# A change to a kernel

A Trainium2 kernel in Tile for eight cores. Each change is traced through the code before it is run; then its result is given, and at the end why.

## The inputs

From the reference program:

~~~python
D_MODEL = 2048
BATCH = 1
SEQ = 256
DEPTH = 1
CHUNK = 64
WINDOW = 128
WINDOW_CHUNKS = WINDOW // CHUNK
ATTN_WIDTH = D_MODEL // 2
ATTN_HEAD_DIM = 64
ATTN_HEADS = ATTN_WIDTH // ATTN_HEAD_DIM
ATTN_KV_HEADS = max(1, ATTN_HEADS // 8)
ATTN_KV_WIDTH = ATTN_KV_HEADS * ATTN_HEAD_DIM
RET_WIDTH = D_MODEL - ATTN_WIDTH
RET_HEADS = 4
RET_HEAD_DIM = RET_WIDTH // RET_HEADS
D_MIX = ATTN_WIDTH + RET_WIDTH
D_FF = ((8 * D_MODEL // 3 + 255) // 256) * 256
ROPE_BASE = 10000.0
EPS = 1e-6
IN_SPLITS = (ATTN_WIDTH, ATTN_KV_WIDTH, ATTN_KV_WIDTH, RET_WIDTH, RET_WIDTH, RET_WIDTH, RET_WIDTH)
D_IN = sum(IN_SPLITS)
kernel_name = 'hybrid_swa_sink_retention_macaron'
_drawn_inputs = setup_float32
def setup_float32(seed: int = 0) -> dict:
    key = jax.random.key(0)
    ks = jax.random.split(key, 16)
    def normal(k, shape, scale):
        return jax.random.normal(k, shape, jnp.float32) * scale
    return {
        'x': normal(ks[0], (BATCH, SEQ, D_MODEL), 1.0),
        'norm_ffn1_w': 1.0 + normal(ks[1], (DEPTH, D_MODEL), 0.02),
        'ffn1_w_gate': normal(ks[2], (DEPTH, D_MODEL, D_FF), D_MODEL ** -0.5),
        'ffn1_w_up': normal(ks[3], (DEPTH, D_MODEL, D_FF), D_MODEL ** -0.5),
        'ffn1_w_down': normal(ks[4], (DEPTH, D_FF, D_MODEL), D_FF ** -0.5),
        'norm_mix_w': 1.0 + normal(ks[5], (DEPTH, D_MODEL), 0.02),
        'w_in': normal(ks[6], (DEPTH, D_MODEL, D_IN), D_MODEL ** -0.5),
        'attn_sinks': normal(ks[7], (DEPTH, ATTN_HEADS), 1.0),
        'ret_gn_w': 1.0 + normal(ks[8], (DEPTH, RET_WIDTH), 0.02),
        'w_out': normal(ks[9], (DEPTH, D_MIX, D_MODEL), D_MIX ** -0.5),
        'norm_ffn2_w': 1.0 + normal(ks[10], (DEPTH, D_MODEL), 0.02),
        'ffn2_w_gate': normal(ks[11], (DEPTH, D_MODEL, D_FF), D_MODEL ** -0.5),
        'ffn2_w_up': normal(ks[12], (DEPTH, D_MODEL, D_FF), D_MODEL ** -0.5),
        'ffn2_w_down': normal(ks[13], (DEPTH, D_FF, D_MODEL), D_FF ** -0.5),
        'norm_final_w': 1.0 + normal(ks[14], (D_MODEL,), 0.02),
    }
def setup_float32(seed=0):
    import zlib
    import numpy as np
    out = dict(_drawn_inputs(seed))
    spreads = {}
    factors = {'norm_ffn1_w': 5.322,
     'norm_mix_w': 3.399,
     'attn_sinks': 171.817,
     'ret_gn_w': 64.432,
     'norm_ffn2_w': 32.869,
     'norm_final_w': 21.64}
    for name, (base, spread) in spreads.items():
        noise = np.random.default_rng([zlib.crc32(name.encode()), seed]).standard_normal(out[name].shape)
        drawn = base * np.exp(spread * noise) if base else spread * noise
        out[name] = __import__('jax').numpy.asarray(drawn.astype(out[name].dtype))
    for name, factor in factors.items():
        out[name] = (out[name] * factor).astype(out[name].dtype)
    return out
def setup_inputs():
    return {k: jnp.asarray(v).astype(jnp.bfloat16) for k, v in setup_float32(0).items()}
~~~

## The kernel

This version passes the check below. Parts that the changes do not touch are left out, as marked.

~~~python
import numpy as np
import ml_dtypes
import concourse.bass as bass
import concourse.tile as tile
from concourse import mybir
from concourse.replica_groups import get_hbm_peer
from contextlib import ExitStack
BF = mybir.dt.bfloat16
F32 = mybir.dt.float32
ACTF = mybir.ActivationFunctionType
ALU = mybir.AluOpType
AX = mybir.AxisListType
ET = mybir.EngineType
GRP = [list(range(8))]
D = 2048
KT = 16
EPS = 1e-6
def input_shard_spec():
    c8 = ("core_a", "core_b", "hbm")
    return {
        "ffn1_w_gate": (None, None, c8),
        "ffn1_w_up": (None, None, c8),
        "ffn1_w_down": (None, c8, None),
        "ffn2_w_gate": (None, None, c8),
        "ffn2_w_up": (None, None, c8),
        "ffn2_w_down": (None, c8, None),
    }
def _tables():
    s = np.arange(256, dtype=np.float64)
    inv = 10000.0 ** (-np.arange(0, 256, 2, dtype=np.float64) / 256.0)
    ang = inv[:, None] * s[None, :]
    trig = np.stack([np.cos(ang), np.sin(ang)], axis=1).astype(np.float32)
    gam = 1.0 - 2.0 ** (-5.0 - np.arange(4, dtype=np.float64))
    m = np.arange(128)[:, None]
# ... lines 35 to 47 left out
    e8[:8, 1] = (i[None, :] % 8 == np.arange(8)[:, None])
    small = np.concatenate([ident, sel.reshape(128, 64), e8.reshape(128, 256)], axis=1).astype(ml_dtypes.bfloat16)
    perm = (i[:, None] == (i[None, :] % 8) * 16 + i[None, :] // 8)
    same_q = (i[:, None] // 8 == i[None, :] // 8)
    sel16 = (i[:, None] % 16 == np.arange(16)[None, :])
    identf = np.eye(128)
    sums = np.concatenate([same_p, same_q, 2.0 * perm, identf, sel16], axis=1).astype(ml_dtypes.bfloat16)
    return trig.reshape(128, 2, 2, 128).transpose(0, 2, 1, 3).reshape(128, 512).copy(), dec.reshape(4, 128, 256), sums, small
def kernel(tc, ins, outs):
# ... lines 57 to 63 left out
    with ExitStack() as es:
        cst = es.enter_context(tc.tile_pool(name="cst", bufs=1))
        wp = es.enter_context(tc.tile_pool(name="wp", bufs=1))
        act = es.enter_context(tc.tile_pool(name="act", bufs=1))
        wk = es.enter_context(tc.tile_pool(name="wk", bufs=3))
        ps = es.enter_context(tc.tile_pool(name="ps", bufs=1, space=bass.MemoryType.PSUM))
        NB = {"gu": 5, "dn": 2, "ex": 1}
        def bank(tag, dtype=F32, shape=(128, 512), name=None):
            return ps.tile(list(shape), dtype, name=name or tag, tag=tag, bufs=NB[tag])
        es.enter_context(tc.manual_schedule(engines={ET.PE, ET.DVE, ET.Activation, ET.Pool, ET.SP}))
        paced = []
        def wload(out, in_, pace=0, after=None):
            i = nc.sync.dma_start(out=out, in_=in_)
            if after is None and pace and len(paced) >= pace:
                after = paced[-pace]
            if after is not None:
                tc.add_manual_dep(i.ins, after.ins.name,
                                  mybir.DependencyInfo(mybir.DependencyClass.Sync, mybir.DependencyReason.DATA),
                                  reason="bounded weight queue")
            paced.append(i)
            return i
        x = ins["x"][0]
        small = cst.tile([128, 448], BF, name="small")
        xin = [wk.tile([128, D], BF, name=f"xin{h}", tag="big4", bufs=5) for h in range(2)]
        nw3s = {0: cst.tile([16, 128], BF, name="nw3"), 16: cst.tile([32, 128], BF, name="nw2")}
# ... lines 89 to 91 left out
        onesb = cst.tile([128, 128], BF, name="onesb")
        nc.gpsimd.memset(onesb[:], 1.0)
        ident_t = cst.tile([128, 128], BF, name="ident")
        nc.gpsimd.affine_select(out=ident_t[:], in_=onesb[:], pattern=[[-1, 128]], compare_op=ALU.is_equal,
                                fill=0.0, base=0, channel_multiplier=1)
        ident = ident_t[:]
        sel = small[:, 128:192].rearrange("p (a c) -> p a c", a=2)
        e8 = [small[0:8, 192:320], small[0:8, 320:448]]
        def gu_weights(pref, pace, hook=None):
# ... lines 101 to 103 left out
            for s in range(8):
                t = wp.tile([128, 2, 2, 704], BF, name=f"wgu{s}", tag=f"wgu{s}")
# ... lines 106 to 117 left out
        def dn_weights(pref, pace):
            dn = ins[pref + "_w_down"][0]
            wd = []
            wdt = wp.tile([128, 2, 512], BF, name="wdt", tag="wdt")
            for q in range(4):
                t = wp.tile([128, 5, 512], BF, name=f"wd{q}", tag=f"wd{q}")
# ... lines 124 to 134 left out
        def hook1(s):
            if s == 0:
                for c in (0, 1024):
                    nc.sync.dma_start(out=xin[1][:, c:c + 1024], in_=x[128:256, c:c + 1024])
            if s == 7:
                nc.sync.dma_start(out=small[:], in_=small_d[:, :])
            if s == 1:
                for j, nm in enumerate(("norm_mix_w", "norm_ffn2_w")):
                    nc.sync.dma_start(out=nw3s[16][j * 16:16 + j * 16, :], in_=ins[nm].rearrange("o (k p) -> (o k) p", p=128))
# ... lines 144 to 148 left out
        samep_b = cst.tile([128, 528], BF, name="samep_b")
        nc.sync.dma_start(out=samep_b[:], in_=samep_d[:, :])
        samep = cst.tile([128, 528], F32, name="samep")
        identf, sel16 = samep[:, 384:512], samep[:, 512:528]
        nws = cst.tile([8, 256], BF, name="nws")
        nc.sync.dma_start(out=nws[:], in_=ins["norm_final_w"].rearrange("(g c) -> g c", c=256))
        trig = cst.tile([128, 2, 256], F32, name="trig")
        def load_trig(h):
            nc.sync.dma_start(out=trig[:, :, h * 128:h * 128 + 128],
                              in_=trig_d[:, :].rearrange("p (h a s) -> p h a s", h=2, a=2)[:, h])
        load_trig(0)
        dec = cst.tile([128, 2, 128], F32, name="dec")
        nc.sync.dma_start(out=dec[:], in_=dec_d[bass.ds(hd, 1), :, :].rearrange("o p (a s) -> (o p) a s", a=2))
        gnw = cst.tile([128, 128], BF, name="gnw")
        nc.sync.dma_start(out=gnw[:], in_=ins["ret_gn_w"][0, bass.ds(pid * 128, 128)].partition_broadcast(128))
        snk = cst.tile([128, 2], BF, name="snk")
        nc.sync.dma_start(out=snk[:], in_=ins["attn_sinks"][0, bass.ds(pid * 2, 2)].partition_broadcast(128))
        xo = [cst.tile([128, 256], BF, name=f"xo{h}") for h in range(2)]
        for h in range(2):
            nc.sync.dma_start(out=xo[h][:], in_=x[bass.ds(pid * 16 + h * 128, 16), :].rearrange("p (g c) -> g p c", c=256))
        win = wp.tile([128, KT, 704], BF, name="win")
# ... lines 170 to 172 left out
        def load_win(lo, src, n, kk, step, after=None):
            wload(win[:, kk:kk + step, lo:lo + n], wi[:, kk:kk + step, bass.ds(src, n)], 4, after)
# ... lines 175 to 180 left out
        def load2(s, a, after=None):
            if a == 0:
                S2.append(wp.tile([128, 2, 2, 704], BF, name=f"wgu{s}", tag=f"wgu{s}"))
            wload(S2[s][:, :, a, :], (g2, u2)[a][:, 2 * s:2 * s + 2, :], 3, after)
        zer = cst.tile([128, 128], BF, name="zer")
        nc.vector.memset(zer[:], 0.0)
        ones = cst.tile([128, 128], F32, name="ones")
        nc.vector.memset(ones[:], 1.0)
        eighth = cst.tile([128, 128], F32, name="eighth")
        nc.vector.memset(eighth[:], 0.125)
        mhalf = cst.tile([128, 16], F32, name="mhalf")
        nc.vector.memset(mhalf[:], -0.5)
        qind = cst.tile([128, 128], BF, name="qind")
        kmask = cst.tile([128, 128], BF, name="kmask")
        nc.gpsimd.memset(qind[:], 0.0)
        nc.gpsimd.memset(kmask[:], 0.0)
        nc.gpsimd.memset(qind[:, 0:64], 1.0)
        nc.gpsimd.memset(kmask[:, 64:128], -1e30)
        selq = cst.tile([128, 8, 128], BF, name="selq")
        nc.gpsimd.memset(selq[:], 0.0)
        def rsqrt(out, v):
            nc.gpsimd.tensor_tensor(out=out, in0=v, in1=mhalf[:, 0:v.shape[1]], op=ALU.pow)
        rs_buf = [act.tile([128, D], BF, name=f"rs{h}") for h in range(2)]
        ag_buf = [act.tile([128, 8, 16, KT], BF, name=f"ag{h}") for h in range(2)]
        st_buf = [act.tile([128, 8, 6], F32, name=f"st{h}") for h in range(2)]
        rb_buf = [act.tile([128, 8, 16], F32, name=f"rb{h}") for h in range(2)]
        sw1 = act.tile([128, 2, 576], BF, name="sw1")
        rot_buf = [act.tile([128, 2, 256], BF, name="rot0")[:], sw1[:, :, 0:256]]
        vg_buf = [act.tile([128, 2, 320], BF, name="vg0")[:], sw1[:, :, 256:576]]
        rf_buf = act.tile([128, 8], F32, name="rf")
# ... lines 211 to 213 left out
        def gather(dst, src, pattern, kind):
            sem = sems.pop()
            n = cc.remote_dma_broadcast_einops(dst, src, remote_sem=sem, **{kind: pattern})
            cc.wait_inc(sem, n, acquire=[dst])
        def swap(buf, src=None):
            sem = sems.pop()
            for arm in tc.SwitchCoreId([ET.Pool], n=128):
                peer = get_hbm_peer(arm.pa)
                mine = buf[:, arm.logical % 2, :]
                cc.remote_dma(mine, mine if src is None else src, remote_sem=sem, pid=peer.peer_pid,
                              routing_id=peer.peer_routing_id, dma_engine_mask=peer.peer_dma_mask)
            cc.wait_inc(sem, 16, acquire=[buf[:, :, :]])
        mm = nc.tensor.matmul
        aw = cst.tile([128, 1], F32, name="aw")
        nc.scalar.activation(aw[:], mhalf[:, 0:1], ACTF.Square)
        warm = bank("ex")
        for i in range(24):
            mm(warm[:, 0:128], lhsT=zer[:], rhs=zer[:], start=True, stop=True)
        w1t = cst.tile([128, 16], F32, name="w1t")
        w2t = cst.tile([128, 32], F32, name="w2t")
        def norm_cols(dst, a, b, tag="ex"):
            pnw = bank(tag, BF, (128, b - a), "pnw")
            nc.tensor.transpose(pnw[:], nw3s[a][:], ident[0:b - a, 0:b - a])
            nc.vector.tensor_copy(dst[:], pnw[:])
        warm = bank("ex")
        hT1 = [wk.tile([128, KT, 128], BF, name=f"hT1{h}", tag="big4", bufs=5) for h in range(2)]
        rbc = [cst.tile([128, 128], F32, name=f"rbc{h}") for h in range(2)]
        ssq = cst.tile([128, 2], F32, name="ssq1")
        def xpose_t(h, k4, tag):
            pt = bank(tag, BF, (128, 4, 128), "pt")
            for j in range(4):
                k = k4 * 4 + j
                nc.tensor.transpose(pt[:, j, :], xin[h][:, k * 128:(k + 1) * 128], ident)
            return pt
        def xpose_e(h, k4, pt):
            if k4 != 2:
                nc.vector.tensor_tensor(out=hT1[h][:, k4 * 4:k4 * 4 + 4, :], in0=pt[:],
                                        in1=w1t[:, k4 * 4:k4 * 4 + 4].unsqueeze(2).to_broadcast([128, 4, 128]), op=ALU.mult)
            else:
                for j in range(4):
                    k = k4 * 4 + j
                    nc.scalar.activation(hT1[h][:, k, :], pt[:, j, :], ACTF.Copy, scale=w1t[:, k:k + 1])
        def rms1_sq(h):
            junk = wk.tile([128, D], BF, name="junk", tag="big4", bufs=5)
            nc.scalar.activation(junk[:], xin[h][:], ACTF.Square, accum_out=ssq[:, h:h + 1])
        def rms1(h):
            v = wk.tile([128, 1], F32, name="v1")
            nc.vector.tensor_scalar(v[:], ssq[:, h:h + 1], 1.0 / D, EPS, ALU.mult, ALU.add)
            r = wk.tile([128, 1], F32, name="r1")
            rsqrt(r[:], v[:])
            dg = wk.tile([128, 128], F32, name="dg", tag="dg", bufs=2)
            nc.vector.tensor_scalar_mul(dg[:], ident, r[:])
            return dg
        def rms1_mm(h, dg):
            pr = bank("ex")
            mm(pr[:, 0:128], lhsT=ones[:], rhs=dg[:], start=True, stop=True)
            nc.scalar.copy(rbc[h][:], pr[:, 0:128])
        nwb = cst.tile([128, 2, 256], F32, name="nwb")
        def norm_w():
            pw = bank("ex")
            for j in range(2):
                mm(pw[:, j * 256:j * 256 + 256], lhsT=e8[j], rhs=nws[:], start=True, stop=True)
            nc.scalar.copy(nwb[:].rearrange("p j c -> p (j c)"), pw[:])
        def tail_copy(slabs, wgt, s):
            nc.vector.tensor_copy(wgt[:, 2 * s:2 * s + 2, :].rearrange("p k (a c) -> p k a c", a=2), slabs[s][:, :, :, 640:704])
        def pair_mm(pt, slabs, rhs, b, k, st, sp):
            t = slabs[k // 2]
            n = 2 if b < 2 else 1
            for j in range(n):
                c = (2 * b + j) * 128
                for gu in range(2):
                    o = (2 * j + gu) * 128
                    mm(pt[:, o:o + 128], lhsT=t[:, k % 2, gu, c:c + 128], rhs=rhs(k),
                       start=st and j == 0 and gu == 0, stop=sp and j == n - 1 and gu == 1)
        def tail_mm(pt, wgt, rhs, k, sp):
            mm(pt[:, 256:384], lhsT=wgt[:, k, :], rhs=rhs(k), start=False, stop=sp)
        def ev_scale(pt, b, rb):
            w = 512 if b < 2 else 384
            sc = wk.tile([128, 4, 128], F32, name="sc", tag="m1", bufs=3)
            nc.vector.tensor_tensor(out=sc[:, 0:w // 128, :], in0=pt[:, 0:w].rearrange("p (a t) -> p a t", t=128),
                                    in1=rb[:].unsqueeze(1).to_broadcast([128, w // 128, 128]), op=ALU.mult)
            return sc[:].rearrange("p a t -> p (a t)")
        def ev_silu(src, b):
            n = 2 if b < 2 else 1
            sg = wk.tile([128, 2, 128], F32, name="sg", tag="sg", bufs=3)
# ... lines 299 to 301 left out
            if b == 2:
                s5 = wk.tile([64, 128], F32, name="s5", tag="s5", bufs=1)
                u5 = wk.tile([64, 128], F32, name="u5", tag="u5", bufs=1)
# ... lines 305 to 308 left out
        def ev_mul(hid, b, r):
            n = 2 if b < 2 else 1
            sg, v, s5, u5 = r
            nc.vector.tensor_tensor(out=hid[:, 2 * b:2 * b + n, :], in0=sg[:, 0:n, :], in1=v[:, :, 1, :], op=ALU.mult)
            if b == 2:
                nc.vector.tensor_tensor(out=hid[0:64, 5, :], in0=s5[:], in1=u5[:], op=ALU.mult)
                nc.vector.tensor_tensor(out=hid[64:128, 5, :], in0=s5[:], in1=u5[:], op=ALU.mult)
        def gu_evac(pts, hid, bs, rb):
            pend = []
            for pt, b in zip(pts, bs):
                src = ev_scale(pt, b, rb) if rb is not None else pt[:]
                pend.append((b, ev_silu(src, b)))
                if len(pend) > 1:
                    ev_mul(hid, *pend.pop(0))
            for t in pend:
                ev_mul(hid, *t)
        class Down:
            def __init__(self, hid, wd, wdt, tags=("dn", "dn")):
                self.hid, self.wd, self.wdt, self.tags = hid, wd, wdt, tags
                self.send = wk.tile([128, D], BF, name="send", tag="big4", bufs=5)
                self.p = {}
            def main(self, q, t0, t1):
                if t0 == 0:
                    self.p[q] = bank(self.tags[q // 2])
                for t in range(t0, t1):
                    mm(self.p[q][:], lhsT=self.hid[:, t, :], rhs=self.wd[q][:, t, :], start=t == 0, stop=False)
            def tails(self, pair, mid=None):
                for b in range(2):
                    q = pair * 2 + b
                    mm(self.p[q][:], lhsT=self.hid[b * 64:b * 64 + 64, 5, :], rhs=self.wdt[b * 64:b * 64 + 64, pair, :], start=False, stop=True)
                if mid is not None:
                    mid()
# ... lines 341 to 347 left out
            def last_main(self, q):
                b = q % 2
                p = [bank(t) for t in ("ex", "dn")] if b else [bank("gu"), bank("gu")]
                for t in range(5):
                    for a in range(2):
                        mm(p[a][:, 0:256], lhsT=self.hid[:, t, :], rhs=self.wd[q][:, t, a * 256:a * 256 + 256], start=t == 0, stop=False)
                for a in range(2):
                    mm(p[a][:, 0:256], lhsT=self.hid[b * 64:b * 64 + 64, 5, :], rhs=self.wdt[b * 64:b * 64 + 64, 1, a * 256:a * 256 + 256], start=False, stop=True)
                o = q * 512
                nc.vector.tensor_copy(self.send[:, o:o + 256], p[0][:, 0:256])
                nc.scalar.copy(self.send[:, o + 256:o + 512], p[1][:, 0:256])
            def pair(self, pair):
                for b in range(2):
                    self.main(pair * 2 + b, 0, 5)
                self.tails(pair)
        xres = [xo[0], xo[1]]
        class Exch:
            def __init__(self, l, h, scale):
                self.l, self.h, self.scale = l, h, scale
                self.tag = "ex" if l == 0 and h == 0 else "dn"
            def send(self, snd, part, n=1024):
                a = part * n
                gather(rs_buf[self.h][:, a:a + n], snd[:, a:a + n], "R (S p) f -> S (R p) f", "rearrange")
            def resid_q(self):
                self.p = bank("gu")
                mm(self.p[:, 0:256], lhsT=samep[:, 256:384], rhs=xres[self.h][:], start=True, stop=False)
            def select_q(self, gs):
                for g in gs:
                    mm(self.p[:, 0:256], lhsT=selq[:, g, :], rhs=rs_buf[self.h][:, g * 256:(g + 1) * 256], start=False, stop=g == 7)
            def select(self, part):
                if part == 0:
                    self.p = bank("ex")
                for a in range(2):
                    for j in (2 * part, 2 * part + 1):
                        g = 2 * j + a
                        mm(self.p[32 * j:32 * j + 32, 0:256], lhsT=sel[:, a, :], rhs=rs_buf[self.h][:, g * 256:(g + 1) * 256],
                           start=a == 0, stop=a == 1)
                if part == 1:
                    self.resid()
            def resid(self):
                self.xn = xn = act.tile([128, 256], F32, name=f"xn{self.l}{self.h}", tag=f"xn{self.h}", bufs=2)
                nc.vector.scalar_tensor_tensor(out=xn[:], in0=self.p[:, 0:256], scalar=self.scale, in1=xres[self.h][:], op0=ALU.mult, op1=ALU.add)
                xres[self.h] = xn
                sq = wk.tile([128, 256], BF, name="sq", tag="sq", bufs=1)
                self.s = wk.tile([128, 1], F32, name="s")
                nc.scalar.activation(sq[:], xn[:], ACTF.Square, accum_out=self.s[:])
            def trans(self):
                p = bank("ex", F32, (128, 2, 128), "ptr")
                for j in range(2):
                    nc.tensor.transpose(p[:, j, :], self.xn[:, j * 128:(j + 1) * 128], identf)
                ho = wk.tile([128, 16, 8, 2], BF, name="ho", tag="ho", bufs=2)
                w = w2t[:, 16 * self.l:16 * self.l + 16].rearrange("p (g j) -> p j g", j=2)
                self.ho_i = nc.vector.tensor_tensor(out=ho[:].rearrange("p t g j -> p j g t"), in0=p[:].rearrange("p j (g t) -> p j g t", t=16),
                                                    in1=w.unsqueeze(3).to_broadcast([128, 2, 8, 16]), op=ALU.mult)
                gather(ag_buf[self.h][:].rearrange("p r t k -> p r (t k)"), ho[:].rearrange("p t g j -> p (t g j)"), "R p f -> S p R f", "repeat")
            def stats(self):
                p2 = bank(self.tag)
                mm(p2[:, 0:1], lhsT=samep[:, 0:128], rhs=self.s[:], start=True, stop=True)
                v = wk.tile([128, 1], F32, name="v")
                nc.vector.tensor_scalar(v[:], p2[:, 0:1], 1.0 / D, EPS, ALU.mult, ALU.add)
                r = wk.tile([128, 1], F32, name="r")
                rsqrt(r[:], v[:])
                self.ss = wk.tile([128, 16], F32, name="ss")
                nc.gpsimd.tensor_tensor(out=self.ss[:], in0=sel16, in1=r[:].to_broadcast([128, 16]), op=ALU.mult)
            def spread(self):
                p3 = bank(self.tag)
                mm(p3[:, 0:16], lhsT=eighth[:], rhs=self.ss[:], start=True, stop=True)
                r16 = wk.tile([128, 16], F32, name="r16")
                self.r16_i = nc.scalar.copy(r16[:], p3[:, 0:16])
                gather(rb_buf[self.h][:], r16[:], "R p f -> S p R f", "repeat")
            def fstats(self):
                p2 = bank("ex")
                mm(p2[:, 0:1], lhsT=samep[:, self.h * 128:(self.h + 1) * 128], rhs=self.s[:], start=True, stop=True)
                v = wk.tile([128, 1], F32, name="v")
                nc.vector.tensor_scalar(v[:], p2[:, 0:1], 1.0 / D, EPS, ALU.mult, ALU.add)
                self.r = wk.tile([128, 1], F32, name="r")
                rsqrt(self.r[:], v[:])
            def finish_a(self):
                hn = wk.tile([128, 256], BF, name="hn", tag="hn", bufs=1)
                nc.vector.scalar_tensor_tensor(out=hn[:], in0=self.xn[:], scalar=self.r[:], in1=nwb[:, 0, :], op0=ALU.mult, op1=ALU.mult)
                gather(ag_buf[0][:].rearrange("p r t k -> p r (t k)"), hn[:], "R p f -> S p R f", "repeat")
            def store_a(self):
                for g in range(8):
                    nc.sync.dma_start(
                        out=outs[0][0, 0:128, g * 256:(g + 1) * 256].rearrange("(r p) c -> p r c", p=16),
                        in_=ag_buf[0][g * 16:(g + 1) * 16, :, :, :].rearrange("p r t k -> p r (t k)"))
            def finish_b(self):
                hn = wk.tile([128, 256], BF, name="hn", tag="hn", bufs=1)
                sq = wk.tile([128, 256], BF, name="sq", tag="sq", bufs=1)
                self.s = wk.tile([128, 1], F32, name="s")
                nc.vector.scalar_tensor_tensor(out=hn[:], in0=self.p[:, 0:256], scalar=0.5, in1=nwb[:, 1, :], op0=ALU.mult, op1=ALU.mult)
                nc.scalar.activation(sq[:], self.p[:, 0:256], ACTF.Square, scale=0.5, accum_out=self.s[:])
                gather(ag_buf[1][:].rearrange("p r t k -> p r (t k)"), hn[:], "R p f -> S p R f", "repeat")
                self.fstats()
                gather(rf_buf[:], self.r[:], "R p f -> S p (R f)", "repeat")
            def store_b(self):
                yo = wk.tile([128, 8, 256], BF, name="yo", tag="big4", bufs=5)
                for r in range(8):
                    src = ag_buf[1][:, r, :, :].rearrange("p t k -> p (t k)")
                    if r in (2, 5):
                        nc.scalar.activation(yo[:, r, :], src, ACTF.Copy, scale=rf_buf[:, r:r + 1])
                    else:
                        nc.vector.tensor_scalar_mul(yo[:, r, :], src, rf_buf[:, r:r + 1])
                    if r in (1, 4, 7):
                        r0 = r - 2 if r > 1 else 0
                        nc.sync.dma_start(
                            out=outs[0][0, 128 + r0 * 16:128 + (r + 1) * 16, :].rearrange("(r p) (g c) -> (p g) r c", p=16, c=256),
                            in_=yo[:, r0:r + 1, :])
        def hrhs(h):
            v = ag_buf[h][:].rearrange("p r t k -> p (r t) k")
            return lambda k: v[:, :, k]
        rhs1 = [lambda k, h=h: hT1[h][:, k, :] for h in range(2)]
        wgt1 = wp.tile([128, KT, 128], BF, name="wgt", tag="wgt")
        pts = [xpose_t(0, k4, "dn") for k4 in range(2)]
        norm_cols(w1t, 0, 16, "gu")
        pts += [xpose_t(0, k4, "gu") for k4 in (2, 3)]
        for k4 in range(4):
            xpose_e(0, k4, pts[k4])
        warm = bank("ex")
        for i in range(8):
            mm(warm[:, 0:128], lhsT=zer[:], rhs=zer[:], start=True, stop=True)
        pA = [bank("gu") for _ in range(3)]
        pB = None
        hidA = wk.tile([128, 6, 128], BF, name="hid", tag="hid", bufs=2)
        hidB = wk.tile([128, 6, 128], BF, name="hid", tag="hid", bufs=2)
        kb = 0
        def b01(k):
            for b in range(2):
                pair_mm(pB[b], S1, rhs1[1], b, k, k == 0, k == KT - 1)
        nfill = (2, 2, 2, 1, 2, 1, 1, 1)
        for s in range(8):
            if s >= 1:
                tail_copy(S1, wgt1, s - 1)
            for k in (2 * s, 2 * s + 1):
                for b in range(3):
                    pair_mm(pA[b], S1, rhs1[0], b, k, k == 0, False if b == 2 else k == KT - 1)
            if s == 0:
                for k4 in range(3):
                    xpose_e(1, k4, xpose_t(1, k4, "dn" if k4 < 2 else "ex"))
                pB = [bank("gu") for _ in range(2)]
            if s >= 1:
                for k in (2 * s - 2, 2 * s - 1):
                    tail_mm(pA[2], wgt1, rhs1[0], k, False)
            if s == 2:
                dgA = rms1(0)
                rms1_sq(1)
            if s == 4:
                rms1_mm(0, dgA)
                dgB = rms1(1)
            if s == 6:
                rms1_mm(1, dgB)
                norm_cols(w2t, 16, 48, "dn")
            for _ in range(nfill[s]):
                b01(kb)
                kb += 1
            if s == 0:
                xpose_e(1, 3, xpose_t(1, 3, "dn"))
                rms1_sq(0)
        tail_copy(S1, wgt1, 7)
        b01(kb)
        kb += 1
        for k in (14, 15):
            tail_mm(pA[2], wgt1, rhs1[0], k, k == 15)
        gu_evac(pA, hidA, range(3), rbc[0])
        while kb < KT:
            b01(kb)
            kb += 1
        gu_evac(pB, hidB, range(2), rbc[1])
        dA = Down(hidA, wd1, wdt1)
        eA, eB = Exch(0, 0, 0.5), Exch(0, 1, 0.5)
        dA.pair(0)
        eA.send(dA.send, 0)
        nc.gpsimd.tensor_copy(samep[:], samep_b[:])
        for g in range(8):
            nc.gpsimd.tensor_copy(selq[:, g, g::8], small[:, 128:144])
        pB2 = bank("gu")
        def b2(k):
            pair_mm(pB2, S1, rhs1[1], 2, k, k == 0, False)
            tail_mm(pB2, wgt1, rhs1[1], k, k == KT - 1)
        for k in range(0, 6):
            b2(k)
        dA.pair(1)
        eA.send(dA.send, 1)
        for k in range(6, KT):
            b2(k)
        gu_evac([pB2], hidB, [2], rbc[1])
        dB = Down(hidB, wd1, wdt1, ("dn", "gu"))
        dB.main(0, 0, 4)
        dB.main(1, 0, 4)
        eA.select(0)
        eA.select(1)
        dB.main(2, 0, 2)
        eA.trans()
        dB.main(2, 2, 4)
        dB.main(0, 4, 5)
        dB.main(1, 4, 5)
        dB.tails(0)
        eB.send(dB.send, 0)
        load_win(*segs[3], 8, 4, dB.ev_i)
        eA.stats()
        dB.main(3, 0, 4)
        dB.main(2, 4, 5)
        dB.main(3, 4, 5)
        dB.tails(1, eA.spread)
        eB.send(dB.send, 1)
        load_win(*segs[3], 12, 4, dB.ev_i)
        wout = wp.tile([128, 2, D], BF, name="wout")
        def load_wout(i, after=None):
            j, c = i // 2, i % 2 * 1024
            wload(wout[:, j, c:c + 1024], ins["w_out"][0, bass.ds(pid * 128 + j * 1024, 128), c:c + 1024], 3, after)
        load_wout(0)
        load_wout(1)
        hm = [hrhs(0), hrhs(1)]
        rbv = [rb_buf[h][:].rearrange("p r t -> p (r t)") for h in range(2)]
        kc = act.tile([128, 256], BF, name="kc")
        vr = act.tile([128, 64], BF, name="vr")
        snk8 = cst.tile([128, 2], BF, name="snk8")
        class Mix:
            def __init__(self, h):
                self.h, self.nb = h, h + 1
            def rqk(self, j, k0=0, k1=KT):
                h = self.h
                if j == 0 and k0 == 0:
                    self.pb = bank("gu")
                c = 128 + 128 * j
                for k in range(k0, k1):
                    mm(self.pb[:, j * 128:(j + 1) * 128], lhsT=win[:, k, c:c + 128], rhs=hm[h](k), start=k == 0, stop=k == KT - 1)
            def decs(self):
                h, nb = self.h, self.nb
                self.dr = wk.tile([128, 2, 128], F32, name="dr", tag="tg", bufs=2)
                nc.vector.tensor_tensor(out=self.dr[:, 0:nb, :], in0=dec[:, 0:nb, :], in1=rbv[h].unsqueeze(1).to_broadcast([128, nb, 128]), op=ALU.mult)
            def rot_send(self):
                h = self.h
                m1 = wk.tile([128, 2, 128], F32, name="m1", tag="sg", bufs=3)
                m2 = wk.tile([128, 2, 128], F32, name="m2", tag="sg", bufs=3)
                pbv = self.pb[:, 0:256].rearrange("p (a t) -> p a t", t=128)
                cs = trig[:, 0, h * 128:(h + 1) * 128].unsqueeze(1).to_broadcast([128, 2, 128])
                sn = trig[:, 1, h * 128:(h + 1) * 128].unsqueeze(1).to_broadcast([128, 2, 128])
                nc.vector.tensor_tensor(out=m1[:], in0=pbv, in1=cs, op=ALU.mult)
                nc.vector.tensor_tensor(out=m2[:], in0=pbv, in1=sn, op=ALU.mult)
                self.rot = rot_buf[h]
                own = [rot_buf[h][:, bass.ds(par, 1), j * 128:j * 128 + 128] for j in range(2)]
                nc.vector.tensor_tensor(out=own[0], in0=m1[:, 0:1, :], in1=m2[:, 1:2, :], op=ALU.subtract)
                self.own_i = nc.vector.tensor_tensor(out=own[1], in0=m2[:, 0:1, :], in1=m1[:, 1:2, :], op=ALU.add)
            def rot_swap(self):
                swap(self.rot)
            def rcol(self):
                h = self.h
                prc = bank("dn")
                mm(prc[:, 0:1], lhsT=rbv[h][0:1, :], rhs=ones[0:1, 0:1], start=True, stop=True)
                self.rc = rc = wk.tile([128, 2], F32, name="rc")
                nc.vector.tensor_copy(rc[:, 0:1], prc[:, 0:1])
                nc.vector.tensor_scalar_mul(rc[:, 1:2], prc[:, 0:1], 0.5)
            def vg(self, k0=0, k1=KT):
                h = self.h
                if k0 == 0:
                    self.pc = bank("gu")
                for k in range(k0, k1):
                    self.vgmm_i = mm(self.pc[:, 0:320], lhsT=hm[h](k), rhs=win[:, k, 384:704], start=k == 0, stop=k == KT - 1)
            def vg_send(self):
                self.vg_i = nc.vector.tensor_scalar_mul(vg_buf[self.h][:, bass.ds(par, 1), :], self.pc[:, 0:320].unsqueeze(1), self.rc[:, 0:1])
                swap(sw1 if self.h else vg_buf[0])
            def kx(self):
                h = self.h
                kd = wk.tile([128, 2, 64], BF, name="kd", tag="kd", bufs=2)
                nc.scalar.copy(kd[:], vg_buf[h][:, 1, 256:320].unsqueeze(1).to_broadcast([128, 2, 64]))
                pK = bank("ex", BF, (128, 128), "pK")
                nc.tensor.transpose(pK[:], kd[:].rearrange("p a c -> p (a c)"), ident)
                nc.vector.tensor_copy(kc[:, h * 128:(h + 1) * 128], pK[:])
            def vr_evac(self):
                self.vt = act.tile([128, 128], BF, name=f"vt{self.h}")
                nc.scalar.copy(self.vt[:], vg_buf[self.h][:, 0, bass.ds(par * 128, 128)])
            def va_evac(self):
                h = self.h
                self.va = act.tile([128, 64], BF, name=f"va{h}")
                nc.scalar.copy(self.va[:], vg_buf[h][:, 0, 256:320])
                src = self.va[64:128, :] if h == 0 else self.va[0:64, :]
                nc.gpsimd.tensor_copy(vr[h * 64:h * 64 + 64, :], src)
            def vgg_t(self):
                self.th = wk.tile([128, 128], F32, name="th", tag="th", bufs=1)
                nc.scalar.activation(self.th[:], vg_buf[self.h][:, 1, bass.ds(par * 128, 128)], ACTF.Tanh, scale=0.5)
            def vgg_m(self):
                h, th = self.h, self.th
                g = vg_buf[h][:, 1, bass.ds(par * 128, 128)]
                sl = wk.tile([128, 128], F32, name="sl", tag="sl", bufs=1)
                nc.vector.scalar_tensor_tensor(out=sl[:], in0=th[:], scalar=1.0, in1=g, op0=ALU.add, op1=ALU.mult)
                self.gg = act.tile([128, 128], F32, name=f"gg{h}")
                nc.vector.scalar_tensor_tensor(out=self.gg[:], in0=sl[:], scalar=0.5, in1=gnw[:], op0=ALU.mult, op1=ALU.mult)
            def qk0(self, k0=0, k1=KT):
                h = self.h
                if k0 == 0:
                    self.pa = bank("gu")
                pa = self.pa
                for k in range(k0, k1):
                    mm(pa[:, 0:128], lhsT=win[:, k, 0:128], rhs=hm[h](k), start=k == 0, stop=k == KT - 1)
                if k1 == KT:
                    self.qT = act.tile([128, 128], BF, name=f"qT{h}")
                    nc.vector.tensor_tensor(out=self.qT[:], in0=pa[:, 0:128], in1=rbv[h], op=ALU.mult)
            def ret_s(self):
                h, nb = self.h, self.nb
                pS = bank("gu")
                self.blocks = [(h, 0)] if h == 0 else [(1, 0), (0, 1)]
                for i, (kh, db) in enumerate(self.blocks):
                    for j in range(2):
                        mm(pS[:, i * 128:(i + 1) * 128], lhsT=M[kh].rot[:, 1, j * 128:j * 128 + 128], rhs=self.rot[:, 0, j * 128:j * 128 + 128], start=j == 0, stop=j == 1)
                self.pT = act.tile([128, 2, 128], BF, name=f"pT{h}")
                for i, (kh, db) in enumerate(self.blocks):
                    self.pT_i = nc.vector.scalar_tensor_tensor(out=self.pT[:, i, :], in0=pS[:, i * 128:(i + 1) * 128], scalar=M[kh].rc[:, 0:1],
                                                   in1=self.dr[:, db, :], op0=ALU.mult, op1=ALU.mult)
            def ret_o(self):
                h, nb = self.h, self.nb
                pR = bank("gu")
                for i, (kh, db) in enumerate(self.blocks):
                    mm(pR[:, 0:128], lhsT=self.pT[:, i, :], rhs=M[kh].vt[:], start=i == 0, stop=i == nb - 1)
                stt = act.tile([128, 6], F32, name=f"stt{h}")
                if True:
                    self.stt_i = nc.vector.bn_stats(stt[:], pR[:, 0:128])
                    gather(st_buf[h][:], stt[:], "R p f -> S p R f", "repeat")
                self.ro = act.tile([128, 128], F32, name=f"ro{h}")
                nc.scalar.copy(self.ro[:], pR[:, 0:128])
            def logits(self):
                h = self.h
                tag = "gu" if h == 0 else "dn"
                self.pL = [bank(tag), bank(tag)]
                for hh in range(2):
                    pr = slice(hh * 64, hh * 64 + 64)
                    p1 = slice(hh * 64, hh * 64 + 1)
                    pL = self.pL[hh]
                    if h == 0:
                        mm(pL[:, 0:128], lhsT=self.qT[pr, :], rhs=kc[pr, 0:128], start=True, stop=False)
                        mm(pL[:, 0:128], lhsT=qind[p1, :], rhs=kmask[p1, :], start=False, stop=False)
                    else:
                        for c in range(2):
                            mm(pL[c * 64:c * 64 + 64, 0:128], lhsT=self.qT[pr, c * 64:c * 64 + 64], rhs=kc[pr, 64 + c * 64:192 + c * 64], start=True, stop=False)
                    mm(pL[:, 128:129], lhsT=onesb[p1, :], rhs=snk8[p1, hh:hh + 1], start=False, stop=True)
            def sm1(self):
                mx = wk.tile([128, 2], F32, name="mx")
                for hh in range(2):
                    nc.vector.tensor_reduce(out=mx[:, hh:hh + 1], in_=self.pL[hh][:, 0:129], axis=AX.X, op=ALU.max)
                nm = wk.tile([128, 2], F32, name="nm")
                nc.vector.tensor_scalar_mul(nm[:], mx[:], -0.125)
                self.nm = nm
            def sm1e(self):
                nm = self.nm
                self.pe = wk.tile([128, 2, 132], F32, name="pe", tag="pe", bufs=2)
                self.sm = wk.tile([128, 2], F32, name="sm")
                for hh in range(2):
                    nc.scalar.activation(self.pe[:, hh, 0:129], self.pL[hh][:, 0:129], ACTF.Exp, bias=nm[:, hh:hh + 1], scale=0.125, accum_out=self.sm[:, hh:hh + 1])
            def sm2(self):
                rd = wk.tile([128, 2], F32, name="rd")
                nc.vector.reciprocal(rd[:], self.sm[:])
                self.pn = wk.tile([128, 2, 128], BF, name="pn", tag="pn", bufs=2)
                for hh in range(2):
                    nc.vector.tensor_scalar_mul(self.pn[:, hh, :], self.pe[:, hh, 0:128], rd[:, hh:hh + 1])
            def att_x(self):
                pX = bank("gu" if self.h else "ex", BF, (128, 2, 128), "pX")
                for hh in range(2):
                    nc.tensor.transpose(pX[:, hh, :], self.pn[:, hh, :], ident)
                self.pXs = wk.tile([128, 2, 128], BF, name="pXs", tag="pXs", bufs=2)
                nc.vector.tensor_copy(self.pXs[:], pX[:])
            def att_o(self):
                pO = bank("gu")
                for hh in range(2):
                    o = pO[hh * 64:(hh + 1) * 64, :]
                    if self.h == 0:
                        mm(o[:, 0:128], lhsT=self.va[:], rhs=self.pXs[:, hh, :], start=True, stop=True)
                    else:
                        mm(o[:, 0:64], lhsT=vr[:], rhs=self.pXs[:, hh, 0:64], start=True, stop=True)
                        mm(o[:, 64:128], lhsT=self.va[:], rhs=self.pXs[:, hh, 64:128], start=True, stop=True)
                self.ao = act.tile([128, 128], BF, name=f"ao{self.h}")
                nc.scalar.copy(self.ao[:], pO[:, 0:128])
            def gn1(self):
                h = self.h
                self.mv = mv = wk.tile([128, 2], F32, name="mv")
                nc.vector.bn_aggr(mv[:], st_buf[h][:, bass.ds(hd * 2, 2), :].rearrange("p a b -> p (a b)"))
                ve = wk.tile([128, 1], F32, name="ve")
                nc.vector.tensor_scalar(ve[:], mv[:, 1:2], EPS, None, ALU.add)
                self.rg = wk.tile([128, 1], F32, name="rg")
                rsqrt(self.rg[:], ve[:])
            def gn2(self):
                mv, rg = self.mv, self.rg
                cn = wk.tile([128, 128], F32, name="cn", tag="cn", bufs=1)
                nc.vector.tensor_scalar(cn[:], self.ro[:], mv[:, 0:1], rg[:], ALU.subtract, ALU.mult)
                self.rt = wk.tile([128, 128], BF, name="rt", tag="rt", bufs=2)
                nc.vector.tensor_tensor(out=self.rt[:], in0=cn[:], in1=self.gg[:], op=ALU.mult)
            def ret_t(self):
                pY = bank("ex", BF, (128, 128), "pY")
                nc.tensor.transpose(pY[:], self.rt[:], ident)
                self.rT = act.tile([128, 128], BF, name=f"rT{self.h}")
                nc.scalar.copy(self.rT[:], pY[:])
            def out_ao(self, q0=0, q1=4):
                if q0 == 0:
                    self.po = [bank("dn"), bank("dn"), bank("gu"), bank("gu")]
                for q in range(q0, q1):
                    mm(self.po[q][:], lhsT=self.ao[:], rhs=wout[:, 0, q * 512:(q + 1) * 512], start=True, stop=False)
            def outproj(self, e):
                send = wk.tile([128, D], BF, name="send", tag="big4", bufs=5)
                p = self.po
                for q in range(4):
                    mm(p[q][:], lhsT=self.rT[:], rhs=wout[:, 1, q * 512:(q + 1) * 512], start=False, stop=True)
                    if q % 2 == 0:
                        nc.vector.tensor_copy(send[:, q * 512:(q + 1) * 512], p[q][:])
                    else:
                        self.out_i = nc.scalar.copy(send[:, q * 512:(q + 1) * 512], p[q][:])
                        e.send(send, q // 2)
        nc.vector.tensor_scalar_mul(snk8[:], snk[:], 8.0)
        def warmup(n, tag="dn"):
            w = bank(tag)
            for _ in range(n):
                mm(w[:, 0:128], lhsT=zer[:], rhs=zer[:], start=True, stop=True)
        M = [Mix(0), Mix(1)]
        A, B = M
        fA, fB = Exch(1, 0, 1.0), Exch(1, 1, 1.0)
        nc.scalar.activation(aw[:], mhalf[:, 0:1], ACTF.Exp)
        A.rqk(0)
        A.rqk(1)
        A.rot_send()
        A.rot_swap()
        load_wout(2, A.own_i)
        A.vg(0, 8)
        A.rcol()
        A.decs()
        A.vg(8, KT)
        A.vg_send()
        eB.select(0)
        eB.select(1)
        A.qk0(0, 12)
        eB.trans()
        A.qk0(12, KT)
        A.ret_s()
        warmup(3)
        A.kx()
        warmup(4)
        A.vr_evac()
        A.ret_o()
        A.vgg_t()
        load_wout(3, A.stt_i)
        load_trig(1)
        for i in range(4):
            load2(i // 2, i % 2)
        A.logits()
        A.sm1()
        A.vgg_m()
        A.sm1e()
        eB.stats()
        A.sm2()
        A.gn1()
        A.va_evac()
        warmup(12, "ex")
        B.rqk(0)
        B.rqk(1, 0, 8)
        A.att_x()
        eB.spread()
        B.rqk(1, 8, 12)
        A.att_o()
        B.rqk(1, 12, KT)
        A.gn2()
        B.rot_send()
        A.out_ao(0, 2)
        A.ret_t()
        A.out_ao(2, 4)
        A.outproj(fA)
        B.vg(0, 12)
        load2(2, 0, B.vgmm_i)
        B.rcol()
        B.decs()
        B.vg(12, KT)
        B.vg_send()
        B.qk0(0, 5)
        fA.select(0)
        fA.select(1)
        B.qk0(5, 13)
        fA.trans()
# ... lines 821 to 840 left out
        wd2, wdt2 = [], wp.tile([128, 2, 512], BF, name="wdt", tag="wdt")
        def load_wd2(q, after=None):
            dn = ins["ffn2_w_down"][0]
            t = wp.tile([128, 5, 512], BF, name=f"wd{q}", tag=f"wd{q}")
            src = dn[0:640, q * 512:(q + 1) * 512].rearrange("(t p) c -> p t c", p=128)
            wload(t[:, 0:3, :], src[:, 0:3, :], 3, after)
            wload(t[:, 3:5, :], src[:, 3:5, :], 3)
            wd2.append(t)
            if q == 0:
                for b in range(2):
                    wload(wdt2[b * 64:b * 64 + 64, :, :], dn[640:704, :].rearrange("p (a b c) -> p a b c", b=2, c=512)[:, :, b, :], 3)
        wgt2 = wp.tile([128, KT, 128], BF, name="wgt", tag="wgt")
        rhs2 = [hrhs(0), hrhs(1)]
        gA, gB = Exch(2, 0, 0.5), Exch(2, 1, 0.5)
        hid2 = [wk.tile([128, 6, 128], BF, name="hid", tag="hid", bufs=2) for _ in range(2)]
        pA = [bank("gu") for _ in range(3)]
        def select_b():
            fB.select(0)
            fB.select(1)
        def out_b():
            B.outproj(fB)
            load2(7, 0, B.out_i)
            load2(7, 1)
            load_wd2(0)
        def trans_b():
            fB.trans()
            for q in range(1, 4):
                load_wd2(q, fB.ho_i if q == 1 else None)
# ... lines 869 to 879 left out
        for k in range(KT):
            for f in between.get(k, ()):
                f()
            for b in range(3):
                pair_mm(pA[b], S2, rhs2[0], b, k, k == 0, False if b == 2 else k == KT - 1)
            if k % 2 == 1:
                tail_copy(S2, wgt2, k // 2)
            if k >= 4:
                tail_mm(pA[2], wgt2, rhs2[0], k - 4, False)
        for k in range(12, 16):
            tail_mm(pA[2], wgt2, rhs2[0], k, k == 15)
        gu_evac(pA, hid2[0], range(3), rbv[0])
        def gu_bank(h, b):
            pt = bank("gu")
            for k in range(KT):
                pair_mm(pt, S2, rhs2[h], b, k, k == 0, k == KT - 1 and b < 2)
                if b == 2:
                    tail_mm(pt, wgt2, rhs2[h], k, k == KT - 1)
            gu_evac([pt], hid2[h], [b], rbv[h])
        dA2 = Down(hid2[0], wd2, wdt2)
        gu_bank(1, 0)
# ... lines 901 to 907 left out
        for k in range(KT):
            pair_mm(pB2, S2, rhs2[1], 2, k, k == 0, False)
            tail_mm(pB2, wgt2, rhs2[1], k, k == KT - 1)
            if k == 14:
                gA.select(0)
                gA.select(1)
        gu_evac([pB2], hid2[1], [2], rbv[1])
        dB2 = Down(hid2[1], wd2, wdt2, ("dn", "gu"))
        dB2.main(0, 0, 4)
# ... lines 917 to 934 left out
~~~

## The check

Each version is built for the chip and then run in the instruction-level simulator with its race detector on. The run must end, and the outputs must be finite and agree with the reference within bounds. A version can fail by a data race, a semaphore race, a deadlock, NaN or inf, wrong values, a read of memory that it has not written, or a refusal by the build. The simulator fills memory that was never written with NaN and refuses most reads of bytes that still belong to an earlier tile. Tile gives a tile its slot at its first write; tiles of one tag take their slots in the order in which the code first writes them, while other ready work may be reordered; a deadlock over slots is found when the kernel is built.

## Change 1, to the kernel above

~~~diff
--- before.py
+++ after.py
@@ -668,22 +668,23 @@
             def logits(self):
                 h = self.h
                 tag = "gu" if h == 0 else "dn"
-                self.pL = [bank(tag), bank(tag)]
+                full = bank(tag)
+                self.pLv = full[:, 0:264].rearrange("p (a c) -> p a c", a=2)
+                self.pL = [self.pLv[:, hh, :] for hh in range(2)]
                 for hh in range(2):
                     pr = slice(hh * 64, hh * 64 + 64)
                     p1 = slice(hh * 64, hh * 64 + 1)
                     pL = self.pL[hh]
                     if h == 0:
-                        mm(pL[:, 0:128], lhsT=self.qT[pr, :], rhs=kc[pr, 0:128], start=True, stop=False)
+                        mm(pL[:, 0:128], lhsT=self.qT[pr, :], rhs=kc[pr, 0:128], start=hh == 0, stop=False)
                         mm(pL[:, 0:128], lhsT=qind[p1, :], rhs=kmask[p1, :], start=False, stop=False)
                     else:
                         for c in range(2):
-                            mm(pL[c * 64:c * 64 + 64, 0:128], lhsT=self.qT[pr, c * 64:c * 64 + 64], rhs=kc[pr, 64 + c * 64:192 + c * 64], start=True, stop=False)
+                            mm(pL[c * 64:c * 64 + 64, 0:128], lhsT=self.qT[pr, c * 64:c * 64 + 64], rhs=kc[pr, 64 + c * 64:192 + c * 64], start=hh == 0, stop=False)
                     mm(pL[:, 128:129], lhsT=onesb[p1, :], rhs=snk8[p1, hh:hh + 1], start=False, stop=True)
             def sm1(self):
                 mx = wk.tile([128, 2], F32, name="mx")
-                for hh in range(2):
-                    nc.vector.tensor_reduce(out=mx[:, hh:hh + 1], in_=self.pL[hh][:, 0:129], axis=AX.X, op=ALU.max)
+                nc.vector.tensor_reduce(out=mx[:], in_=self.pLv[:, :, 0:129], axis=AX.X, op=ALU.max)
                 nm = wk.tile([128, 2], F32, name="nm")
                 nc.vector.tensor_scalar_mul(nm[:], mx[:], -0.125)
                 self.nm = nm
~~~

### Trace

1. Hunks in order.
 - `logits` allocates one tile `full = bank(tag)` (tag "gu" for h=0, "dn" for h=1) instead of two. It views columns 0:264 as [128, 2, 132], and `self.pL[hh]` becomes a slice at fp32 offset 0 or 132.
 - The logits matmuls' `start=True` becomes `start=hh == 0`, for h=0 and for both `c` of h=1.
 - `sm1` replaces two reductions with one over `self.pLv[:, :, 0:129]` into `mx` [128, 2].

2. Shape and bank size. 264 fp32 are 1056 bytes, and one bank holds 2048. Head 0 uses columns 0..128 and head 1 uses 132..260. The unused columns 129..131 and 261..263 are read by nobody: `sm1` takes 0:129 of each 132, and `sm1e` reads `self.pL[hh][:, 0:129]`. No unwritten word is read.

3. Do the flags give the right sums? For h=0, head 0's `qT[0:64]` matmul starts and writes 128 partitions, so the bits of the whole bank clear in all four quadrants and those of columns 0..127 are set. The mask matmul adds to them. The sink matmul on column 128 finds its bit clear and overwrites. Head 1 writes 132..259 with `start=False`, finds clear bits and overwrites; its mask adds, and column 260 overwrites. For h=1, head 0's c=0 clears quadrants 0 and 1, and c=1 clears quadrants 2 and 3; head 1's two matmuls then overwrite at 132..259. Going by these bits alone, the values are right if the writes go in order, and the other head's sum is not cleared.

4. Is the reduction legal? `in_` is [128, 2, 129], one PSUM input, reduced over the innermost axis to [128, 2], which is `mx[:]`. `nm` is formed from both columns, as before. The Exp reads on ScalarE follow through `nm`, so VectorE has finished with the bank before ScalarE reads it. This closes.

5. Can the slots deadlock? "gu" has 5 and "dn" has 2. Each call now takes one tile fewer, so a later tile of the tag waits on a tile that is no later in the order than before. `full` is released after the two Exps, like the old pair. The call to `B.logits` lies in left-out lines, but a removed allocation adds no wait.

6. Which array rows do the writers of the shared bank use? Head 0: `qT[0:64]` (K=64, rows 0..63), then `qind[0:1]` and `onesb[0:1]` (K=1, row strip 0). Head 1: `qT[64:128]` (rows 64..127), then `qind[64:65]` and `onesb[64:65]` (row strip 64). Every operand of head 1 starts at partition 64, and every operand of head 0 at partition 0. These are different row tiles.

7. Did the old code put them in one bank? It did not: `[bank(tag), bank(tag)]` gave each head its own tile, hence its own bank. Within one head the row groups overlap at strip 0 or strip 64. `tails` likewise sends `b * 64` halves to separate `self.p[q]` tiles.

8. What orders the two heads now? At the boundary, head 0 ends with `onesb[0:1]` into column 128 on 128 partitions, and head 1 begins with `qT[64:128]` into columns 132..259: same bank, same quadrants for h=0. For h=1 the c=0 write covers quadrants 0 and 1, which the sink write also covers. Both are on TensorE, so no semaphore lies between them. The Trainium skill's PSUM page says different row tiles cannot access one bank at the same time and that software must keep them apart; it reports PSUM_COLLISION or wrong sums for such pairs in one bank and quadrant. Disjoint columns do not help, since a collision goes by bank and quadrant. Tile gives two TensorE instructions queue order only, and this is its stated exception.

9. Does in-order completion close it? The Trainium skill's TensorE page says matmuls start and end in program order, yet those of different row tiles overlap, starting about 4 ns apart. Order of completion therefore does not separate the accesses. One doubt remains: the adjacent pair has K=1 and K=64, which may be two tiling modes, while the measured case is of one mode. The Trainium skill does not say that a mode change drains the array.

10. Weighing: shapes, reduction and slots close. The fault found is two row tiles writing one bank with nothing between them, met first in `A.logits()`. The forecast is a PSUM bank conflict reported as a data race, with the mode difference as the main uncertainty.

Verdict before the run: it fails with a data race (chance of passing: 30 in 100).

### Result

The version failed with a data race.

~~~text
concourse.bass_interp.WorkerRaceCondition: Worker process crashed during simulation: 6 (exit code 1)
Worker 6 raised bass_rust.PsumBankConflict: PSUM bank conflict (core 5): PE WRITE(gu_1309) and the earlier PE WRITE(gu_1309) both use PSUM bank 7, partitions 0-31, and nothing orders them: the earlier instruction is PE instruction #1125 and engine PE is only synchronized with PE instructions through #1113. PSUM collision: two Tensor Engine matmuls from different row tiles (stationary operands at SBUF partitions 0 and 64, tiling mode 64x128) write the same PSUM bank quadrant (partitions 0-127 and 0-127) without ordering. The PE array runs different row tiles of one tiling mode concurrently; on  [cut]
Prior Instruction I-1310 :  PE Matmult wait:S[DVE_88]>=61 out=[dt.float32@gu_1309_set:[[512, 128], [1, 128]]] in=[dt.bfloat16@kc_900_set:[[256, 64], [1, 128]], dt.bfloat16@qT0_1268_set:[[128, 64], [1, 128]]] start_tensor_calc=True stop_tensor_calc=False tile_size=(64, 128) tile_position=(0, 0) ldweights=False  layer=timed_kernel
Current Instruction I-1313 :  PE Matmult out=[dt.float32@gu_1309_set+132:[[512, 128], [1, 128]]] in=[dt.bfloat16@kc_900_set+16384:[[256, 64], [1, 128]], dt.bfloat16@qT0_1268_set+8192:[[128, 64], [1, 128]]] start_tensor_calc=False stop_tensor_calc=False tile_size=(64, 128) tile_position=(64, 0) ldweights=False  layer=timed_kernel
Prior Instruction Traceback:
File "kernel.py", line 789, in kernel
A.logits()
File "kernel.py", line 679, in logits
mm(pL[:, 0:128], lhsT=self.qT[pr, :], rhs=kc[pr, 0:128], start=hh == 0, stop=False)
~~~

## Trying a fix

Steps 6 and 8 found it. In `A.logits()` on core 5, I-1310 is head 0's `qT` matmul at partition 0, I-1313 head 1's at partition 64, both 64x128, writing `gu_1309` in bank 7. The repair must give all writers one row start; a block-diagonal `kc` does.

~~~diff
--- before.py
+++ after.py
@@ -560,5 +560,6 @@
         hm = [hrhs(0), hrhs(1)]
         rbv = [rb_buf[h][:].rearrange("p r t -> p (r t)") for h in range(2)]
-        kc = act.tile([128, 256], BF, name="kc")
+        kc = act.tile([128, 2, 256], BF, name="kc")
+        nc.vector.memset(kc[:], 0.0)
         vr = act.tile([128, 64], BF, name="vr")
         snk8 = cst.tile([128, 2], BF, name="snk8")
@@ -614,5 +615,6 @@
                 pK = bank("ex", BF, (128, 128), "pK")
                 nc.tensor.transpose(pK[:], kd[:].rearrange("p a c -> p (a c)"), ident)
-                nc.vector.tensor_copy(kc[:, h * 128:(h + 1) * 128], pK[:])
+                for a in range(2):
+                    nc.vector.tensor_copy(kc[a * 64:a * 64 + 64, a, h * 128:(h + 1) * 128], pK[a * 64:a * 64 + 64, :])
             def vr_evac(self):
                 self.vt = act.tile([128, 128], BF, name=f"vt{self.h}")
@@ -673,14 +675,12 @@
                 self.pL = [self.pLv[:, hh, :] for hh in range(2)]
                 for hh in range(2):
-                    pr = slice(hh * 64, hh * 64 + 64)
-                    p1 = slice(hh * 64, hh * 64 + 1)
                     pL = self.pL[hh]
                     if h == 0:
-                        mm(pL[:, 0:128], lhsT=self.qT[pr, :], rhs=kc[pr, 0:128], start=hh == 0, stop=False)
-                        mm(pL[:, 0:128], lhsT=qind[p1, :], rhs=kmask[p1, :], start=False, stop=False)
+                        mm(pL[:, 0:128], lhsT=self.qT[:], rhs=kc[:, hh, 0:128], start=hh == 0, stop=False)
+                        mm(pL[:, 0:128], lhsT=qind[0:1, :], rhs=kmask[0:1, :], start=False, stop=False)
                     else:
                         for c in range(2):
-                            mm(pL[c * 64:c * 64 + 64, 0:128], lhsT=self.qT[pr, c * 64:c * 64 + 64], rhs=kc[pr, 64 + c * 64:192 + c * 64], start=hh == 0, stop=False)
-                    mm(pL[:, 128:129], lhsT=onesb[p1, :], rhs=snk8[p1, hh:hh + 1], start=False, stop=True)
+                            mm(pL[c * 64:c * 64 + 64, 0:128], lhsT=self.qT[:, c * 64:c * 64 + 64], rhs=kc[:, hh, 64 + c * 64:192 + c * 64], start=hh == 0, stop=False)
+                    mm(pL[:, 128:129], lhsT=onesb[0:1, :], rhs=snk8[0:1, hh:hh + 1], start=False, stop=hh == 1)
             def sm1(self):
                 mx = wk.tile([128, 2], F32, name="mx")
~~~

Every logits operand now starts at partition 0, so no two writers of the bank are separate row tiles. The zero half of `kc` removes the other head from each 128-row sum, and `qT` is finite. The single tile and reduction stay. The cost is 512 more bytes per partition, which likely fit. The main risks are a use of `kc` in a left-out line and a fault that the conflict hid. Chance of passing: 85 in 100.

The patched version passed the check.

The pass confirms that the logits sums hold with every stationary operand at partition 0, for both halves, and that the larger `kc` fits; the patched version was not run on a chip. It cures the fault, keeping the single tile and single reduction. It gives up the 64-row operands and adds a memset and a second copy. `stop=hh == 1` was not tested alone. One row start is not the only repair, as the try's "must" suggests: a separate tile for each head, as before the change, avoids the conflict too, but takes back the single tile. No other printed place needs mending.

## Why change 1 failed

The deciding rule is the one that step 8 takes from the PSUM page: different row tiles must not write one bank quadrant at the same time, and software must keep them apart. Before the change `[bank(tag), bank(tag)]` protected these lines.

On the chip, that page measures error 1004 or wrong sums for different row tiles of one tiling mode that write one bank quadrant. Whether the K=1 matmuls between the two `qT` matmuls separate that pair there is not run.

The trace in hindsight. Steps 6 to 8 decided it and hold. Step 8 looked at the adjacent pair, the sink of head 0 and `qT` of head 1, while the message names the two `qT` matmuls.

That settles the doubt of step 9 for the checker: the named pair is of one mode, and the K=1 matmuls between do not order it. The 1056 bytes of step 2 and the walk of step 3 through the `start` flags recount correctly. The failing run did not get to report the h=1 case; the patched version passed with both halves.

To carry over. When TensorE outputs that had separate PSUM tiles are packed into one bank, compare the start partitions of their stationary operands: different row tiles of one tiling mode that write one bank quadrant with nothing to order them conflict even at disjoint columns.
